# A change to a kernel

A Trainium2 kernel in Tile. Each change is traced through the code before it is run; then its result is given, and at the end why.

## The inputs

From the reference program:

~~~python
D_MODEL = 1024
BATCH = 1
SEQ = 512
DEPTH = 1
CHUNK = 64
POOL_WIDTH = D_MODEL // 2
POOL_GROUPS = 4
POOL_GROUP_DIM = POOL_WIDTH // POOL_GROUPS
POOL_WINDOWS = (2, 4, 8, 16)
CONV_WIDTH = D_MODEL // 2
CONV_K = 31
D_FF = 4 * D_MODEL
IN_COLS = POOL_WIDTH + 2 * CONV_WIDTH + 2 * D_MODEL
EPS = 1e-6
DEPTH_2 = 2
N_A_LAYERS = DEPTH_2 // 2
N_B_LAYERS = DEPTH_2 - N_A_LAYERS
A_HEADS = 8
A_DK = 128
A_DV = 128
A_CONV = 4
A_CHUNK = 64
A_QK = A_HEADS * A_DK
A_V = A_HEADS * A_DV
A_IN = 2 * A_QK + 2 * A_V + 2 * A_HEADS
B_HEADS = 16
B_KV_HEADS = 4
B_GROUP = B_HEADS // B_KV_HEADS
B_DH = 64
B_WINDOW = 128
B_BLOCK = 128
FFN_DIM = 2816
FFN_CONV = 3
_drawn_inputs = setup_inputs
def setup_inputs(seed=0):
    out = dict(first_inputs(seed))
    for name, value in second_inputs(seed + 1).items():
        if name != "x":
            out[name + "_2"] = value
    return out
def setup_inputs(seed=0):
    import zlib
    import numpy as np
    out = dict(_drawn_inputs(seed))
    spreads = {}
    factors = {'conv_ln_b': 5.376,
     'a_onorm_2': 3.128,
     'kv_norm_2': 4.917,
     'kv_b_2': 5.575,
     'b_norm_2': 8.0,
     'b_b_q_2': 8.0,
     'b_b_o_2': 14.699,
     'f_conv_b_2': 4.492,
     'b_sinks_2': 8.0}
    for name, (base, spread) in spreads.items():
        noise = np.random.default_rng([zlib.crc32(name.encode()), seed]).standard_normal(out[name].shape)
        drawn = base * np.exp(spread * noise) if base else spread * noise
        out[name] = __import__('jax').numpy.asarray(drawn.astype(out[name].dtype))
    for name, factor in factors.items():
        out[name] = (out[name] * factor).astype(out[name].dtype)
    return out
~~~

## The kernel

This version passes the check below. Parts that the changes do not touch are left out, as marked.

~~~python
from contextlib import ExitStack
from itertools import chain, islice
import numpy as np
import concourse.bass as bass
import concourse.tile as tile
from concourse import mybir
from concourse._compat import with_exitstack
F32 = mybir.dt.float32
F32R = mybir.dt.float32r
I32 = mybir.dt.int32
AF = mybir.ActivationFunctionType
ALU = mybir.AluOpType
PSUM = bass.MemoryType.PSUM
P = 128
S = 512
D = 1024
NT = D // P
NB = S // P
Q = 32
ROWS = Q + 8
EPS = 1e-6
CONV_K = 31
WINDOWS = (2, 4, 8, 16)
FH = 2816
NH = FH // P
HEADS = 8
NEG = -1.0e30
def _stream(w, order=None):
    k, m = w.shape[0] // P, w.shape[1] // P
    t = w.reshape(k, P, m, P).transpose(2, 0, 1, 3)
    if order is not None:
        t = t[np.asarray(order)]
    t = t.reshape(k * m // 8, 8, P, P).transpose(0, 2, 1, 3)
    return np.ascontiguousarray(t.reshape(k * m // 8, P, 8 * P))
def _col(v):
    return v.reshape(-1, P).T
def _taps(w):
    k, c = w.shape
    return w.reshape(k, c // P, P).transpose(2, 1, 0).reshape(P, -1)
EARLY = 12
W_IN_ORDER = [c for j in range(4) for c in (4 + j, 8 + j)] + [
    c for j in range(8) for c in (12 + j, 20 + j)]
W_IN_ORDER[8 + EARLY:8 + EARLY] = range(4)
A_IN_ORDER = [c for h in range(8) for c in (8 + h, h, 16 + h)] + list(range(24, 32))
F_UP_ORDER = [c for j in range(NH) for c in (j, NH + j)]
O_PHASES = 16, 32
O_ORDER = [(m, k) for m in range(NT) for k in range(4)] + [(m, k) for k in range(4, NT) for m in range(3)] + [
    (m, k) for m in range(3, NT) for k in range(4, NT)]
HALVES = slice(0, S // 2), slice(S // 2, S)
SPLIT = 24
AHEAD = 7
VECS = {}
NA, NBB = 14, 7
XLEAD = 1
SD = 6, 11, 14
GROUP = 4
STAGES = ("mixer1", "mlp1", "delta", "ffn0", "attn", "ffn1", "final")
def _pack(i):
    f = {k: np.asarray(v) for k, v in i.items()}
    vecs = {
        "pool_scale": _col(f["pool_scale"][0]),
        "conv_w": _taps(f["conv_w"][0]),
        "conv_b": _col(f["conv_b"][0]),
        "ln_g": _col(f["conv_ln_g"][0]),
        "ln_b": _col(f["conv_ln_b"][0]),
        "g_mix_post": _col(f["norm_mix_post"][0]),
        "g_mlp_pre": _col(f["norm_mlp_pre"][0]),
        "g_mlp_post": _col(f["norm_mlp_post"][0]),
        "a_norm": _col(f["a_norm_2"][0]),
        "a_conv": _taps(f["a_conv_w_2"][0]),
        "a_onorm": _col(f["a_onorm_2"][0]),
        "kv_norm": _col(f["kv_norm_2"]),
        "kv_bk": _col(f["kv_b_2"][:256]),
        "b_norm": _col(f["b_norm_2"][0]),
        "bq": _col(_qperm(f["b_b_q_2"][0])),
        "bo": _col(f["b_b_o_2"][0]),
        "f_norm0": _col(f["f_norm_2"][0]),
        "f_norm1": _col(f["f_norm_2"][1]),
        "f_conv0": _taps(f["f_conv_w_2"][0]),
        "f_conv1": _taps(f["f_conv_w_2"][1]),
        "f_b0": _col(f["f_conv_b_2"][0]),
        "f_b1": _col(f["f_conv_b_2"][1]),
        "final": _col(f["final_norm_2"]),
    }
    o = 0
    for k, v in vecs.items():
        VECS[k] = (o, v.shape[1])
        o += v.shape[1]
    a = {"vecs": np.ascontiguousarray(np.concatenate(list(vecs.values()), axis=1))}
    a["first"] = np.ascontiguousarray(_col(f["norm_mix_pre"][0]))
    a["xT"] = np.ascontiguousarray(f["x"][0].T.reshape(NT, P, S))
    a["w_in"] = _stream(f["w_in"][0], W_IN_ORDER)
    a["pool_w"] = np.ascontiguousarray(f["pool_w"][0].transpose(1, 0, 2).reshape(P, 4 * P))
    a["w_pool_out"] = _stream(f["w_pool_out"][0])
    a["w_conv_out"] = _stream(f["w_conv_out"][0])
    a["w_o"] = _stream(f["w_o"][0])
    a["w_up"] = _stream(f["w_up"][0])
    wd = f["w_down"][0]
    a["w_down0"] = _stream(wd[:2048])
    a["w_down1"] = _stream(wd[2048:])
    cnt = np.zeros((P, 64), np.float32)
    for g, w in enumerate(WINDOWS):
        cnt[:, g * 16:g * 16 + w] = 1.0 / np.arange(1, w + 1, dtype=np.float32)
    a["cnt"] = cnt
    a["ident"] = np.eye(P, dtype=np.float32)
    w = f["a_w_in_2"][0]
    a["a_w_in"] = _stream(w[:, :4096], A_IN_ORDER)
    ba = np.zeros((D, P), np.float32)
    ba[:, :16] = w[:, 4096:]
    a["a_w_ba"] = _stream(ba)
    a["a_rows"] = np.ascontiguousarray(np.broadcast_to(
        np.concatenate([f["a_A_log_2"][0], f["a_dt_bias_2"][0]])[None], (P, 16)))
    wo = f["a_w_out_2"][0]
    a["a_w_out0"] = _stream(wo[:D // 2])
    a["a_w_out1"] = _stream(wo[D // 2:])
    for n in range(2):
        a[f"f_up{n}"] = _stream(f["f_w_up_2"][n], F_UP_ORDER)
        a[f"f_down{n}"] = _stream(f["f_w_down_2"][n])
    a["kw"] = _stream(f["kv_w_2"][:, :256])
    a["vw"] = np.ascontiguousarray(f["kv_w_2"][:, 256:].reshape(2, 4, P, 256).transpose(0, 2, 1, 3).reshape(2, P, 1024))
    a["vb"] = np.ascontiguousarray(np.broadcast_to(f["kv_b_2"][None, 256:], (P, 256)))
    a["wq"] = _stream(_qperm(f["b_w_q_2"][0]))
    a["wo"] = _stream(np.concatenate([_qperm(f["b_w_o_2"][0].T).T[k * P:k * P + P, m * P:m * P + P]
                                      for m, k in O_ORDER], axis=1))
    so = _qperm(np.repeat(f["b_sinks_2"][0], 64))[::64]
    a["sinks"] = np.ascontiguousarray(np.broadcast_to(so[None], (P, 16)))
    dist = np.arange(P)[:, None] + P - np.arange(2 * P)[None, :]
    a["dist"] = np.where((dist >= 0) & (dist < P), -dist, NEG).astype(np.float32)
    i = np.arange(P)
    a["tri"] = (i[:, None] <= i[None, :]).astype(np.float32)
    a["negtri"] = np.where(i[:, None] <= i[None, :], 0.0, NEG).astype(np.float32)
    return a
def _qperm(w):
    idx = []
    for base in (0, 8):
        for j in range(4):
            for h in (base + j, base + 4 + j):
                idx.extend(range(h * 64, h * 64 + 64))
    return w[..., np.asarray(idx)]
class OutProj:
    LEAD = 3
    def __init__(self, net, src, xs, done):
        self.net, self.xs, self.done, self.k = net, xs, done, 0
        self.kt = len(xs)
        self.st = net.stream(src, self.kt)
        self.ps = None
    def grow(self, aux=0):
        self.ps = [self.net.acc() for _ in range(self.LEAD)] + [self.net.aux() for _ in range(aux)]
    def head(self, upto):
        if self.ps is None:
            self.grow()
        while self.k < upto:
            for m, ps in enumerate(self.ps):
                self.net.mm3(ps, self.st(m, self.k), self.xs[self.k], self.k == 0, self.k == self.kt - 1)
                yield
            self.k += 1
    def rest(self):
        for _ in self.head(self.kt):
            pass
        for m, ps in enumerate(self.ps):
            self.done(m, ps)
        for m in range(len(self.ps), NT):
            self.done(m, self.net.lin(self.st, m, self.xs))
class Net:
    def __init__(self, ctx, tc, a, out, stages):
        self.tc, self.nc, self.a, self.out, self.stages = tc, tc.nc, a, out, stages
        e = ctx.enter_context
        self.cp = e(tc.tile_pool(name="cp", bufs=1))
        self.wp = e(tc.tile_pool(name="wp", bufs=3))
        self.xp = e(tc.tile_pool(name="xp", bufs=NT))
        self.hp = e(tc.tile_pool(name="hp", bufs=52))
        self.ctx = ctx
        self.tp = e(tc.tile_pool(name="tp", bufs=6))
        self.sp = e(tc.tile_pool(name="sp", bufs=12))
        self.dp = e(tc.tile_pool(name="dp", bufs=4, space=bass.MemoryType.DRAM))
# ... lines 176 to 180 left out
    def name(self, s):
        self.n += 1
        return f"{s}{self.n}"
    def const(self, src, dt=F32):
        t = self.cp.tile(list(src.shape), dt, name=self.name("c"))
        self.nc.sync.dma_start(out=t, in_=src)
        return t
    def hconst(self, src):
        t = self.hid()[:, :src.shape[1]]
        self.nc.sync.dma_start(out=t, in_=src)
        return t
    def hid(self, dt=F32):
        return self.hp.tile([P, S], dt, tag="hid", name=self.name("h"))
    def tmp(self, dt=F32):
        return self.tp.tile([P, S], dt, tag="tmp", name=self.name("t"))
    def small(self, w=NB):
        return self.sp.tile([P, w], F32, tag="sm", name=self.name("s"))
    def acc(self):
        return self.ps.tile([P, S], F32, tag="mm", name=self.name("m"))
    def aux(self):
        return self.pa.tile([P, S], F32, tag="aux", name=self.name("a"))
    def vec(self, name, j=0):
        if name is None:
            return self.first[:, j:j + 1]
        o, _ = VECS[name]
        return self.vecs[:, o + j:o + j + 1]
    def weights(self, src, cols=8 * P):
        nc = self.nc
        raw = self.wp.tile([P, 8 * P], F32, tag="wr", name=self.name("wr"), bufs=3)[:, :cols]
        wh = self.wp.tile([P, 8 * P], F32R, tag="wh", name=self.name("wh"))[:, :cols]
        wl = self.wp.tile([P, 8 * P], F32R, tag="wl", name=self.name("wl"))[:, :cols]
        p = self.tc.cur_priority
        self.marks.append(p)
        with self.tc.high_priority(offset=p - self.marks[max(0, len(self.marks) - self.lead)]):
            nc.sync.dma_start(out=raw, in_=src)
            nc.scalar.copy(out=wh, in_=raw)
            nc.vector.tensor_tensor(out=wl, in0=raw, in1=wh.bitcast(F32), op=ALU.subtract)
        return wh, wl
    def later(self, step):
        p = self.tc.cur_priority
        self.slot = max(self.slot, p) + step
        return self.tc.high_priority(offset=p - self.slot)
    def stream(self, src, kt, units=()):
        units = dict(enumerate(units))
        def block(m, k):
            b = m * kt + k
            u, o = divmod(b, 8)
            if u not in units:
                units[u] = self.weights(src[u])
            wh, wl = units[u]
            return wh[:, o * P:(o + 1) * P], wl[:, o * P:(o + 1) * P]
        return block
    def mm3(self, ps, w, x, start, stop):
        nc = self.nc
        nc.tensor.matmul(ps, lhsT=w[0], rhs=x[0], start=start, stop=False)
        nc.tensor.matmul(ps, lhsT=w[0], rhs=x[1], start=False, stop=False)
        nc.tensor.matmul(ps, lhsT=w[1], rhs=x[0], start=False, stop=stop)
    def lin_steps(self, st, m, xs, done):
        ps = self.acc()
        n = len(xs)
        for k in range(n):
            self.mm3(ps, st(m, k), xs[k], k == 0, k == n - 1)
            if k == n - 1:
                done(ps)
            yield
    def lin(self, st, m, xs):
        got = []
        for _ in self.lin_steps(st, m, xs, got.append):
            pass
        return got[0]
    @staticmethod
    def weave(*jobs):
        jobs = [[g, n, 0] for g, n in jobs]
        while jobs:
            j = min(jobs, key=lambda t: (t[2] + 0.5) / t[1])
            j[2] += 1
            if next(j[0], jobs) is jobs:
                jobs.remove(j)
    def split(self, src, hi, lo, scale=None):
        nc = self.nc
        if scale is None:
            nc.scalar.copy(out=hi, in_=src)
            nc.vector.tensor_tensor(out=lo, in0=src, in1=hi.bitcast(F32), op=ALU.subtract)
        else:
            nc.scalar.activation(out=hi, in_=src, func=AF.Copy, scale=scale)
            nc.vector.scalar_tensor_tensor(out=lo, in0=src, scalar=scale, in1=hi.bitcast(F32),
                                           op0=ALU.mult, op1=ALU.subtract)
        return hi, lo
    def xsplit(self, k, src, scale):
        hi = self.xp.tile([P, S], F32R, tag="xh", name=self.name("xh"))
        lo = self.xp.tile([P, S], F32R, tag="xl", name=self.name("xl"))
        return self.split(src, hi, lo, scale)
    def hsplit(self, src, scale=None):
        return self.split(src, self.hid(F32R), self.hid(F32R), scale)
    def rsqrt(self, v, e=None):
        nc = self.nc
        y, t = self.small(v.shape[1]), self.small(v.shape[1])
        nc.vector.tensor_scalar(out=y.bitcast(I32), in0=v.bitcast(I32), scalar1=-0.5,
                                scalar2=float(0x5F3759DF), op0=ALU.mult, op1=ALU.add)
        for _ in range(3):
            if e is None:
# ... lines 282 to 290 left out
    def colsum(self, x):
        ps = self.aux()
        for b in range(NB):
            self.nc.tensor.matmul(ps[:, b:b + 1], lhsT=x[:, b * P:(b + 1) * P], rhs=self.ones[:, 0:1],
                                  start=True, stop=True)
        return ps[:, :NB]
    def bcast(self, y, copy=True):
        nc = self.nc
        dg = self.tmp()
        for b in range(NB):
            nc.vector.tensor_scalar(out=dg[:, b * P:(b + 1) * P], in0=self.ident, scalar1=y[:, b:b + 1],
                                    scalar2=None, op0=ALU.mult)
        ps = self.aux()
        nc.tensor.matmul(ps, lhsT=self.ones, rhs=dg, start=True, stop=True)
        if not copy:
            return ps
        R = self.tp.tile([P, S], F32, tag="R", name=self.name("R"), bufs=2)
        nc.scalar.copy(out=R, in_=ps)
        return R
    def sumsq(self, acc, src):
        nc = self.nc
        if acc is None:
            acc = self.tp.tile([P, S], F32, tag="sq", name=self.name("sq"), bufs=2)
            nc.scalar.activation(out=acc, in_=src, func=AF.Square)
            return acc
        t = self.tmp()
        nc.scalar.activation(out=t, in_=src, func=AF.Square)
        nc.vector.tensor_tensor(out=acc, in0=acc, in1=t, op=ALU.add)
        return acc
    def rms(self, acc, n, copy=True):
        v = self.small()
        self.nc.vector.tensor_scalar(out=v, in0=self.colsum(acc), scalar1=1.0 / n, scalar2=EPS,
                                     op0=ALU.mult, op1=ALU.add)
        y = self.rsqrt(v)
        return y, self.bcast(y, copy)
    def setup(self):
        nc, a = self.nc, self.a
        self.vecs = self.cp.tile(list(a["vecs"].shape), F32, name="vecs")
        self.x = [self.hid() for _ in range(NT)]
        self.first = self.cp.tile([P, NT], F32, name="first")
        nc.sync.dma_start(out=self.first, in_=a["first"])
        self.ahead = self.weights(a["w_in"][0])
        for k in range(NT):
            nc.sync.dma_start(out=self.x[k], in_=a["xT"][k])
            if k == XLEAD:
                self.marks = [self.tc.cur_priority] * self.lead
        nc.sync.dma_start(out=self.vecs, in_=a["vecs"])
        self.ident = self.const(a["ident"])
        self.cnt = self.const(a["cnt"])
        self.ones = self.cp.tile([P, P], F32, name="ones")
        nc.gpsimd.memset(self.ones, 1.0)
    def prenorm(self, gain):
        sq, xs = None, []
        for k in range(NT):
            xs.append(self.xsplit(k, self.x[k], self.vec(gain, k)))
        for k in range(NT):
            sq = self.sumsq(sq, self.x[k])
        return xs, self.rms(sq, D)
    def lin_split(self, st, kt, xs, done):
        blocks = [(m, k) for m in range(NT) for k in range(kt)]
        mixed = blocks[-SPLIT][0] if blocks[-SPLIT][1] else None
        ps = {}
        def step(m, k, c):
            key = m, c.start if m == mixed else 0
            if key not in ps:
                ps[key] = self.acc()
            x = xs[k]
            self.mm3(ps[key][:, c], st(m, k), (x[0][:, c], x[1][:, c]), k == 0, k == kt - 1)
            if k == kt - 1:
                done(m, ps[key], c)
        for m, k in blocks[:-SPLIT]:
            for c in HALVES if m == mixed else (slice(0, S),):
                step(m, k, c)
        for c in HALVES:
# ... lines 365 to 367 left out
    def fold(self, sq, src, c, first):
        nc = self.nc
        if first:
            nc.scalar.activation(out=sq[:, c], in_=src, func=AF.Square)
            return
        t = self.tmp()
        nc.scalar.activation(out=t[:, c], in_=src, func=AF.Square)
        nc.vector.tensor_tensor(out=sq[:, c], in0=sq[:, c], in1=t[:, c], op=ALU.add)
    def half_rms(self, sq, i):
        nc = self.nc
        ps, h = self.aux(), S // 2
        for j in range(2):
            nc.tensor.matmul(ps[:, j:j + 1], lhsT=self.blk(sq, 2 * i + j), rhs=self.ones[:, 0:1],
                             start=True, stop=True)
        v = self.small(2)
        nc.vector.tensor_scalar(out=v, in0=ps[:, 0:2], scalar1=1.0 / D, scalar2=EPS, op0=ALU.mult, op1=ALU.add)
        y = self.rsqrt(v)
        dg = self.tmp()
        for j in range(2):
            nc.vector.tensor_scalar(out=self.blk(dg, j), in0=self.ident, scalar1=y[:, j:j + 1], scalar2=None,
                                    op0=ALU.mult)
        nc.tensor.matmul(ps[:, h:], lhsT=self.ones, rhs=dg[:, :h], start=True, stop=True)
        return ps[:, h:]
    def begin(self, gain, heads=()):
# ... lines 392 to 397 left out
        R = []
        next(steps)
        for i in range(2):
            next(steps, None)
            R.append(self.half_rms(sq, i))
        xs = [(self.xp.tile([P, S], F32R, tag="xh", name=self.name("xh")),
               self.xp.tile([P, S], F32R, tag="xl", name=self.name("xl"))) for _ in range(NT)] if gain else []
        pss = [self.acc() for _ in heads]
        for i, c in enumerate(HALVES):
            for k in range(NT):
# ... lines 408 to 410 left out
                if gain:
                    hi, lo = self.split(x, xs[k][0][:, c], xs[k][1][:, c], self.vec(gain, k))
                    for (st, m), ps in zip(heads, pss):
                        self.mm3(ps[:, c], st(m, k), (hi, lo), k == 0, k == NT - 1)
        if not gain:
            return
# ... lines 417 to 420 left out
    def mixer1(self):
        nc, a = self.nc, self.a
        xs, (_, R) = self.prenorm(None)
# ... lines 424 to 442 left out
        def gate(j):
            pg = self.lin(st, 8 + j + (4 if j >= EARLY else 0), xs)
            t = self.hid()
            nc.vector.tensor_tensor(out=t, in0=pg, in1=R, op=ALU.mult)
            nc.scalar.activation(out=t, in_=t, func=AF.Sigmoid)
            gates.append(t)
# ... lines 449 to 473 left out
        M = self.aux()
# ... lines 475 to 499 left out
        sq = self.tp.tile([P, S], F32, tag="sq", name=self.name("sq"), bufs=2)
        ys = [self.hid() for _ in range(NT)]
        def done(m, ps, c):
            self.fold(sq, ps[:, c], c, m == 0)
            nc.scalar.activation(out=ys[m][:, c], in_=ps[:, c], func=AF.Copy, scale=self.vec("g_mix_post", m))
        self.carry = self.lin_split(st, NT, merged, done), sq, ys
    def mlp1(self):
        nc, a = self.nc, self.a
        st = self.stream(a["w_up"], NT)
        xs, (_, R), pss = self.begin("g_mlp_pre", [(st, m) for m in range(3)])
# ... lines 510 to 524 left out
        sq = self.tp.tile([P, S], F32, tag="sq", name=self.name("sq"), bufs=2)
        def done(m, ps, c):
            t = part[m][:, c]
            nc.vector.tensor_tensor(out=t, in0=ps[:, c], in1=t, op=ALU.add)
            self.fold(sq, t, c, m == 0)
            nc.scalar.activation(out=t, in_=t, func=AF.Copy, scale=self.vec("g_mlp_post", m))
# ... lines 531 to 533 left out
    def sized(self, w, tag, bufs, dt=F32):
        return self.sp.tile([P, w], dt, tag=tag, name=self.name(tag), bufs=bufs)
    def conv4(self, ps, R, c, u=None):
# ... lines 537 to 547 left out
        return out
    def blk(self, t, b):
        return t[:, b * P:(b + 1) * P]
    def transpose4(self, src):
        ps = self.aux()
        for b in range(NB):
            self.nc.tensor.transpose(self.blk(ps, b), self.blk(src, b), self.ident)
        return ps
    def c4(self, t):
        return t[:, :P].rearrange("p (b c) -> p b c", c=Q)
    def quads(self):
        for q in range(0, P, Q):
            yield slice(q, q + Q)
    def mm4(self, lhs, rhs, k=slice(0, P), m=slice(0, P), n=slice(0, P)):
        ps = self.aux()
        o = slice(0, m.stop - m.start)
        for b in range(NB):
            self.nc.tensor.matmul(self.blk(ps, b)[o, n], lhsT=self.blk(lhs, b)[k, m], rhs=self.blk(rhs, b)[k, n],
                                  start=True, stop=True)
        return ps
    def rep(self, t, p=slice(0, P)):
        return t[p].unsqueeze(1).to_broadcast([p.stop - p.start, NB, t.shape[1]])
    def v4(self, t):
        return t[:, :S].rearrange("p (b c) -> p b c", c=P)
    def spill(self, t):
        d = self.dp.tile([P, S], F32, tag="spill", name=self.name("spill"), bufs=8)
        self.nc.sync.dma_start(out=d, in_=t)
        return d
    def unspill(self, d):
        t = self.hid()
        self.nc.sync.dma_start(out=t, in_=d)
        return t
    def delta_scalars(self, ps, y):
        nc, a = self.nc, self.a
        V, A = nc.vector, nc.scalar
        col = lambda n: self.cp.tile([P, NB, n], F32, name=self.name("d"))
# ... lines 584 to 590 left out
        V.tensor_scalar(out=t, in0=ba[:, :, 0:8], scalar1=-1.0, scalar2=80.0, op0=ALU.mult, op1=ALU.min)
        A.activation(out=t, in_=t, func=AF.Exp)
        V.tensor_scalar(out=t, in0=t, scalar1=1.0, scalar2=None, op0=ALU.add)
        V.reciprocal(out=beta, in_=t)
        rows = self.const(a["a_rows"])
        na = self.cp.tile([P, 8], F32, name="na")
        A.activation(out=na, in_=rows[:, 0:8], func=AF.Exp)
        yield
        z, e, u, c, sp = col(8), col(8), col(8), col(8), col(8)
        V.tensor_tensor(out=z, in0=ba[:, :, 8:16], in1=self.rep(rows[:, 8:16]), op=ALU.add)
        A.activation(out=e, in_=z, func=AF.Abs)
        A.activation(out=e, in_=e, func=AF.Exp, scale=-1.0)
        V.tensor_scalar(out=u, in0=e, scalar1=1.0, scalar2=None, op0=ALU.add)
        V.scalar_tensor_tensor(out=c, in0=u, scalar=-1.0, in1=e, op0=ALU.add, op1=ALU.subtract)
        V.reciprocal(out=sp, in_=u)
        V.tensor_tensor(out=c, in0=c, in1=sp, op=ALU.mult)
        A.activation(out=u, in_=u, func=AF.Ln)
        V.scalar_tensor_tensor(out=sp, in0=z, scalar=0.0, in1=u, op0=ALU.max, op1=ALU.add)
        V.tensor_tensor(out=sp, in0=sp, in1=c, op=ALU.subtract)
        g = col(8)
        V.scalar_tensor_tensor(out=g, in0=sp, scalar=-1.0, in1=self.rep(na), op0=ALU.mult, op1=ALU.mult)
        yield
        ps = self.aux()
# ... lines 614 to 621 left out
        A.activation(out=egl, in_=gl, func=AF.Exp)
        A.activation(out=egc, in_=gc, func=AF.Exp)
        V.tensor_tensor(out=ekl, in0=gl, in1=gc, op=ALU.subtract)
        A.activation(out=ekl, in_=ekl, func=AF.Exp)
        V.tensor_scalar(out=neg, in0=egc, scalar1=-1.0, scalar2=None, op0=ALU.mult)
# ... lines 627 to 632 left out
        A.copy(out=rows[0:ROWS], in_=pr[0:ROWS])
        lo = slice(Q, ROWS)
        V.tensor_tensor(out=rows[lo], in0=pr[lo], in1=rows[lo].bitcast(F32), op=ALU.subtract)
        ngc = col(8)
        V.tensor_scalar(out=ngc, in0=gc, scalar1=-1.0, scalar2=None, op0=ALU.mult)
        self.d = dict(ngc=ngc, beta=beta, egc=egc, ekl=ekl, egl=egl, neg=neg, rows=rows)
    def decay(self, h):
        pg = self.aux()
        self.nc.tensor.matmul(pg, lhsT=self.blk(self.sel[h // 4], h % 4), rhs=self.d["rows"], start=True, stop=False)
        self.nc.tensor.matmul(pg, lhsT=self.identr, rhs=self.negtri, start=False, stop=True)
        E = self.hid()
        for b in range(NB):
            self.nc.scalar.activation(out=self.blk(E, b), in_=self.blk(pg, b), func=AF.Exp,
                                      bias=self.d["ngc"][:, b, h:h + 1])
        return E
    def delta_fill(self, st, xs, R, start):
        for u in range(start, 3 * HEADS):
            yield from self.lin_steps(st, u, xs, lambda ps, u=u: self.projected(u, ps, R))
        yield from self.delta_gate(st, range(HEADS), xs, R)
    def projected(self, u, ps, R, scaled=None):
        h, i = divmod(u, 3)
        self.heads[h]["kqv"[i]] = self.conv4(ps, R, (8, 0, 16)[i] + h, scaled)
    def delta_a(self, h):
        nc, d, s = self.nc, self.d, self.heads[h]
        V, A = nc.vector, nc.scalar
        yield
        ss, junk = self.small(8), self.tmp()
        pk, kT = self.transpose4(s["k"]), self.hid()
        for b in range(NB):
            A.activation(out=self.blk(junk, b), in_=self.blk(pk, b), func=AF.Square, accum_out=ss[:, b:b + 1])
        A.copy(out=kT, in_=pk)
# ... lines 664 to 668 left out
        V.tensor_scalar(out=v, in0=ss, scalar1=EPS, scalar2=None, op0=ALU.add)
# ... lines 670 to 672 left out
        A.copy(out=vT, in_=self.transpose4(s["v"]))
# ... lines 674 to 685 left out
        E = self.decay(h)
        self.heads[h] = dict(E=E, k=s["k"], kd=kT, vb=vT, q=s["q"], x=x, z=z, rk=rk, rq=r[:, 4:8])
        yield
    def delta_b(self, h):
        nc, s = self.nc, self.heads[h]
        V = nc.vector
        LT, E = self.hid(), s["E"]
# ... lines 693 to 710 left out
    def delta_solve(self, g):
        nc = self.nc
        V = nc.vector
        src, dst = self.scr[g]
        n, m, h = GROUP * 4 * NB, Q // 2, S // Q
        L, W = [self.hid(), self.hid()], self.hid()
# ... lines 717 to 740 left out
        for i in range(2):
            k = slice(i * m // 2, (i + 1) * m // 2)
            nc.scalar.copy(out=L3[i][rows(0), 1], in_=W3[rows(1), k])
            V.tensor_copy(out=L3[i][rows(0), 0], in_=W3[rows(0), k])
            nc.sync.dma_start(out=dst.rearrange("h b d (u j) i -> u (h b d) j i", u=2)[i],
                              in_=L[i][rows(0)].rearrange("p (j i) -> p j i", i=Q))
        TT = self.hid()
# ... lines 748 to 751 left out
    def delta_merge(self, g):
        nc = self.nc
        V, A, T = nc.vector, nc.scalar, nc.tensor
        hs = [self.heads[GROUP * g + i] for i in range(GROUP)]
        n = GROUP * NB
        q = list(self.quads())
        top, bot = slice(0, 64), slice(64, P)
        cq = lambda t: t.rearrange("p (n c) -> p n c", c=Q)
        at = lambda i: (hs[i // NB], i % NB)
        TTc, Tc, M = self.inv[g], self.hid(), self.hid()
        V.transpose(out=Tc, in_=TTc)
# ... lines 763 to 767 left out
        for k, t in enumerate(T64):
            for i in range(2):
                A.copy(out=t[q[i], :, i * Q:(i + 1) * Q], in_=half(Tq[q[i]], k))
        for s in hs:
            s["TT"] = s["LT"]
# ... lines 773 to 775 left out
        for i in range(n):
            s, b = at(i)
            for k in (0, 2):
                T.matmul(p[q[k], i * Q:(i + 1) * Q], lhsT=self.v4(s["LT"])[q[k], b, q[k + 1]], rhs=Tq[q[k], i],
                         start=True, stop=True)
        A.copy(out=M[q[1]], in_=p[q[0]])
        V.tensor_copy(out=M[q[3]], in_=p[q[2]])
        yield
        for i, s in enumerate(hs):
            for d in range(4):
                o, t = s["t4"][q[d], :, q[d]], TTq[q[d], i * NB:(i + 1) * NB]
                if d % 2:
                    A.copy(out=o, in_=t)
                else:
                    V.tensor_copy(out=o, in_=t)
        p, r = self.aux(), self.aux()
        for i in range(n):
            c = slice(i * Q, (i + 1) * Q)
            T.matmul(p[q[0], c], lhsT=TTq[q[1], i], rhs=Mq[q[1], i], start=True, stop=True)
            T.matmul(r[q[2], c], lhsT=Mq[q[3], i], rhs=TTq[q[3], i], start=True, stop=True)
        for k, t in enumerate(T64):
            A.copy(out=t[q[1], :, 0:Q], in_=half(cq(p)[q[0]], k))
        yield
        for i in range(n):
            T.matmul(r[q[0], i * Q:(i + 1) * Q], lhsT=Mq[q[1], i], rhs=TTq[q[1], i], start=True, stop=True)
        for i, s in enumerate(hs):
            for k, f in ((0, A.copy), (2, V.tensor_copy)):
                f(out=s["t4"][q[k], :, q[k + 1]], in_=cq(r)[q[k], i * NB:(i + 1) * NB])
        yield
        c64 = lambda t: t.rearrange("p (n c) -> p n c", c=64)
        Ms = [None] * GROUP
        def left(h, i, p):
            s, b = at(h * NB + i)
            T.matmul(p[top, i], lhsT=self.v4(s["LT"])[top, b, bot], rhs=T64[h // 2][top, i], start=True, stop=True)
        def right(h, i, p):
            s, b = at(h * NB + i)
            T.matmul(p[bot, i], lhsT=Ms[h][bot, i], rhs=s["t4"][bot, b, bot], start=True, stop=True)
        for h in range(0, GROUP + 2, 2):
            pl, pr = (self.aux() if h < GROUP else None), (self.aux() if h else None)
# ... lines 815 to 819 left out
            if h < GROUP:
                M = self.hid()
                A.copy(out=M[bot], in_=pl[top])
                Ms[h] = c64(M)
            if h:
                for i in range(2):
                    V.tensor_copy(out=hs[h - 2 + i]["t4"][top, :, bot], in_=c64(pr)[bot, i * NB:(i + 1) * NB])
            yield
    def delta_c(self, h):
        nc, d, s = self.nc, self.d, self.heads[h]
        V, A = nc.vector, nc.scalar
        O = s["q"]
        state = None
        for n in range(NB):
            B = lambda t: self.blk(s[t], n)
            p = self.aux()
            w = B("vb")
            if n:
                nc.tensor.matmul(p[:, 3 * P:], lhsT=B("k"), rhs=state, start=True, stop=True)
                V.scalar_tensor_tensor(out=w, in0=p[:, 3 * P:], scalar=d["neg"][:, n, h:h + 1], in1=w,
                                       op0=ALU.mult, op1=ALU.add)
                nc.tensor.matmul(p[:, P:2 * P], lhsT=B("q"), rhs=state, start=True, stop=True)
                yield
            nc.tensor.matmul(p[:, 0:P], lhsT=B("TT"), rhs=w, start=True, stop=True)
            A.activation(out=w, in_=p[:, 0:P], func=AF.Copy, scale=s["x"][:, n:n + 1])
            yield
            new = B("kd")
            if n < NB - 1:
                nc.tensor.matmul(p[:, 3 * P:], lhsT=new, rhs=w, start=True, stop=True)
            nc.tensor.matmul(p[:, 2 * P:3 * P], lhsT=B("AT"), rhs=w, start=True, stop=True)
            if n < NB - 1:
                if n:
# ... lines 852 to 855 left out
                state = new
            o = self.blk(O, n)
            A.copy(out=o, in_=p[:, 2 * P:3 * P])
            if n:
                V.scalar_tensor_tensor(out=o, in0=p[:, P:2 * P], scalar=d["egc"][:, n, h:h + 1], in1=o,
                                       op0=ALU.mult, op1=ALU.add)
            yield
    def delta_d(self, h):
        nc, s = self.nc, self.heads[h]
        V, A = nc.vector, nc.scalar
        O = s["q"]
        so, c, t, junk = self.small(), self.small(), self.small(), self.tmp()
        for b in range(NB):
            A.activation(out=self.blk(junk, b), in_=self.blk(O, b), func=AF.Square, accum_out=so[:, b:b + 1])
        V.tensor_scalar(out=c, in0=s["rq"], scalar1=P ** -0.5, scalar2=None, op0=ALU.mult)
        V.tensor_tensor(out=t, in0=c, in1=c, op=ALU.mult)
        V.tensor_tensor(out=t, in0=t, in1=so, op=ALU.mult)
        V.tensor_scalar(out=t, in0=t, scalar1=1.0 / P, scalar2=EPS, op0=ALU.mult, op1=ALU.add)
        r = self.rsqrt(t)
        V.tensor_tensor(out=r, in0=r, in1=c, op=ALU.mult)
        for b in range(NB):
            V.tensor_scalar(out=self.blk(O, b), in0=self.blk(O, b), scalar1=r[:, b:b + 1], scalar2=None, op0=ALU.mult)
        yield
        oT = s["k"]
        A.copy(out=oT, in_=self.transpose4(O))
        yield
        self.heads[h] = oT
    def delta_gate(self, st, hs, xs, R):
        nc = self.nc
        for h in hs:
            def done(ps, h=h):
                g, t = self.tmp(), self.hid()
                nc.vector.tensor_tensor(out=g, in0=ps, in1=R, op=ALU.mult)
                nc.scalar.activation(out=t, in_=g, func=AF.Silu)
                self.gates[h] = t
            yield from self.lin_steps(st, 24 + h, xs, done)
    def delta_begin(self):
        nc, a = self.nc, self.a
        A = nc.scalar
        st = self.stream(a["a_w_in"], NT)
        xs, (y, R), pss = self.begin("a_norm", [(self.stream(a["a_w_ba"], NT), 0), (st, 0), (st, 1)])
        bar = self.hid()
        A.copy(out=bar[0:16, :], in_=pss[0][0:16, :])
        ps = self.aux()
        us = [self.hid() for _ in range(AHEAD)]
        def scaled(u, p):
            nc.vector.tensor_tensor(out=us[u], in0=p, in1=R, op=ALU.mult)
# ... lines 903 to 905 left out
        self.identr = self.cp.tile([P, P], F32R, name="identr")
        A.copy(out=self.identr, in_=self.ident)
        self.sel = [self.hid(F32R) for _ in range(2)]
        for i, t in enumerate(self.sel):
# ... lines 910 to 912 left out
        self.negtri = self.hid(F32R)
        t = self.hconst(a["negtri"])
        for b in range(NB):
            A.copy(out=self.blk(self.negtri, b), in_=t)
        def scalars():
            for b in range(NB):
                nc.tensor.transpose(ps[:, b * 16:(b + 1) * 16], bar[0:16, b * P:(b + 1) * P], self.ident[0:16, 0:16])
            yield from self.delta_scalars(ps, y)
        def more():
            for u in range(2, AHEAD):
                yield from self.lin_steps(st, u, xs, lambda p, u=u: scaled(u, p))
        self.weave((more(), NT * (AHEAD - 2)), (scalars(), 5))
        self.inv = [None] * (HEADS // GROUP)
        self.scr = [[self.dp.tile([GROUP, NB, 4, Q, Q], F32, tag="scr", name=self.name("scr")) for _ in range(2)]
# ... lines 927 to 931 left out
    def delta(self):
        nc, a = self.nc, self.a
        V, A = nc.vector, nc.scalar
        if self.begun is None:
            self.delta_begin()
        st, xs, R = self.begun
        self.gates = [None] * HEADS
        os = [None] * HEADS
        def gated(hs):
            for h in hs:
                t = self.gates[h]
                V.tensor_tensor(out=t, in0=t, in1=self.heads[h], op=ALU.mult)
                os[h] = self.hsplit(t, self.vec("a_onorm"))
                yield
        def done(j, ps):
            V.tensor_tensor(out=self.x[j], in0=ps, in1=self.x[j], op=ALU.add)
        def unit(u):
            if u < 3 * HEADS:
                return self.lin_steps(st, u, xs, lambda ps: self.projected(u, ps, R))
            return self.delta_gate(st, [u - 3 * HEADS], xs, R)
        def first():
            so = self.stream(self.a["a_w_out0"], NT // 2)
            for m in range(NT):
                yield from self.lin_steps(so, m, os[:4], lambda ps, m=m: done(m, ps))
# ... lines 956 to 958 left out
        K = lambda n: (chain(*(unit(next(kqv)) for _ in range(n))), n * NT)
        G = lambda n: (chain(*(unit(next(gate)) for _ in range(n))), n * NT)
        H = lambda n: (islice(half, n), n)
        join = lambda *jobs: (chain(*(j[0] for j in jobs)), sum(j[1] for j in jobs))
        a, b, c = self.delta_a, self.delta_b, self.delta_c
        w = self.weave
        self.x = [self.spill(t) for t in self.x]
        C = lambda h: (c(h), 11)
        D = lambda *hs: (chain(*(self.delta_d(h) for h in hs)), 2 * len(hs))
        A = lambda *jobs: (chain(*jobs), sum(5 if j.__name__ == "delta_a" else 2 for j in jobs))
# ... lines 969 to 998 left out
    def ffn(self, i):
        nc, a = self.nc, self.a
        V, A = nc.vector, nc.scalar
        xs, (_, R) = self.prenorm(f"f_norm{i}")
        st = self.stream(a[f"f_up{i}"], NT)
        hs = []
        def conv3(ps, c, tag):
            u, y = self.tmp(), self.tmp()
            w = [self.vec(f"f_conv{i}", 3 * c + t) for t in range(3)]
            V.tensor_tensor(out=u, in0=ps, in1=R, op=ALU.mult)
            A.activation(out=y, in_=u, func=AF.Identity, scale=w[2], bias=self.vec(f"f_b{i}", c))
            for d in range(1, 3):
                V.scalar_tensor_tensor(out=y[:, d:], in0=u[:, :S - d], scalar=w[2 - d], in1=y[:, d:],
                                       op0=ALU.mult, op1=ALU.add)
            return y
        for j in range(NH):
# ... lines 1015 to 1017 left out
            V.tensor_tensor(out=u, in0=u, in1=g, op=ALU.mult)
            hs.append(self.hsplit(u))
        st = self.stream(a[f"f_down{i}"], NH)
        if i:
            sq = self.tp.tile([P, S], F32, tag="sq", name=self.name("sq"), bufs=2)
            def done(m, ps, c):
                x = self.x[m][:, c]
                V.tensor_tensor(out=x, in0=ps[:, c], in1=x, op=ALU.add)
                self.fold(sq, x, c, m == 0)
            self.carry = self.lin_split(st, NH, hs, done), sq
            return
        for j in range(NT):
            ps = self.lin(st, j, hs)
            V.tensor_tensor(out=self.x[j], in0=ps, in1=self.x[j], op=ALU.add)
    def attn(self):
        nc, a = self.nc, self.a
        V, A, T = nc.vector, nc.scalar, nc.tensor
        kx = [self.hsplit(self.x[k], self.vec("kv_norm", k)) for k in range(NT)]
        xs, (y, R) = self.prenorm("b_norm")
        st = self.stream(a["kw"], NT)
        kT = []
        for j in range(2):
            ps = self.lin(st, j, kx)
            t = self.hid()
            V.tensor_tensor(out=t, in0=ps, in1=R, op=ALU.mult)
            V.tensor_scalar(out=t, in0=t, scalar1=self.vec("kv_bk", j), scalar2=0.125, op0=ALU.add, op1=ALU.mult)
            kT.append(t)
        vb = self.hconst(a["vb"])
        sinks = self.const(a["sinks"])
        dist = self.hconst(a["dist"])
        vw = [self.weights(a["vw"][i]) for i in range(2)]
        v = []
        for b in range(NB):
            ps = self.acc()[:, :256]
            for k in range(NT):
                w = [t[:, (k % 4) * 256:(k % 4 + 1) * 256] for t in vw[k // 4]]
                x0, x1 = self.blk(kx[k][0], b), self.blk(kx[k][1], b)
                T.matmul(ps, lhsT=x0, rhs=w[0], start=k == 0, stop=False)
                T.matmul(ps, lhsT=x0, rhs=w[1], start=False, stop=False)
                T.matmul(ps, lhsT=x1, rhs=w[0], start=False, stop=k == NT - 1)
            t = self.hid()[:, :256]
            V.scalar_tensor_tensor(out=t, in0=ps, scalar=y[:, b:b + 1], in1=vb, op0=ALU.mult, op1=ALU.add)
            v.append(t)
        def bias(i):
            t = self.hid()
            for hh in range(2):
                h = 8 * (i // 4) + (i % 4) + 4 * hh
                A.activation(out=t[:, hh * 256:(hh + 1) * 256], in_=dist, func=AF.Copy,
                             scale=float(np.float32(2.0 ** (-8.0 * (h + 1) / 16))))
            return t
        def keys(t):
            got = []
            for hh in range(2):
                own = slice(64 * hh, 64 * hh + 64)
                hi, lo = self.hid(F32R), self.hid(F32R)
                for r in (slice(0, 64), slice(64, P)):
                    A.copy(out=hi[r], in_=t[own])
                for r in (slice(0, 64), slice(64, P)):
                    V.tensor_tensor(out=lo[r], in0=t[own], in1=hi[own].bitcast(F32), op=ALU.subtract)
                got.append((hi, lo))
            return got
        st = self.stream(a["wq"], NT)
        self.pairs = [None] * NT
        os = [None] * NT
        st_o, ps = self.stream(a["wo"], 1), {}
        def project(lo, hi):
            for b in range(lo, hi):
                m, k = O_ORDER[b]
                if m not in ps:
                    ps[m] = self.acc()
                self.mm3(ps[m], st_o(b, 0), os[k], k % 4 == 0, k % 4 == 3)
                if k == 3:
                    V.scalar_tensor_tensor(out=self.x[m], in0=ps.pop(m), scalar=self.vec("bo", m), in1=self.x[m],
                                           op0=ALU.add, op1=ALU.add)
                if k == 7:
                    V.tensor_tensor(out=self.x[m], in0=ps.pop(m), in1=self.x[m], op=ALU.add)
                yield
        for i in range(NT + 2):
            jobs = []
            if i < NT:
                jobs.append((self.attn_q(st, i, xs, R), 8))
            if 0 <= i - 1 < NT:
                if i % 4 == 1:
                    kk = keys(kT[i // 4])
                jobs.append((self.attn_a(i - 1, kk, bias(i - 1), sinks), NA))
            if 0 <= i - 2 < NT:
                jobs.append((self.attn_b(i - 2, v, os), NBB))
            if i >= NT:
                n = [0, *O_PHASES][i - NT:i - NT + 2]
                jobs.append((project(*n), n[1] - n[0]))
            self.weave(*jobs)
        for _ in project(O_PHASES[-1], len(O_ORDER)):
            pass
    def attn_q(self, st, j, xs, R):
        V, A = self.nc.vector, self.nc.scalar
        def done(ps):
            q, b = self.tmp(), self.vec("bq", j)
            V.tensor_tensor(out=q, in0=ps, in1=R, op=ALU.mult)
            top, bot = slice(0, 64), slice(64, P)
            self.pairs[j] = self.hid(F32R), self.hid(F32R)
            for t, own, other in zip(self.pairs[j], (top, bot), (bot, top)):
                A.activation(out=t[own], in_=q[own], func=AF.Identity, bias=b[own])
                V.scalar_tensor_tensor(out=t[other], in0=q[own], scalar=b[own], in1=t[own].bitcast(F32),
                                       op0=ALU.add, op1=ALU.subtract)
        return self.lin_steps(st, j, xs, done)
    def attn_a(self, j, kt, bias, sinks):
        nc, q = self.nc, self.pairs[j]
        V, A, T = nc.vector, nc.scalar, nc.tensor
        m, den, es = self.small(8), self.small(8), self.small(8)
        s = [self.hid() for _ in range(NB)]
        for b2 in range(0, NB, 2):
            p = [self.aux(), self.aux()]
            for b in (b2, b2 + 1):
                lo = 0 if b else P
                for hh in range(2):
                    for t in range(2):
                        T.matmul(p[hh][:, (b - b2) * 256 + lo:(b - b2) * 256 + 256], lhsT=self.blk(q[hh], b),
                                 rhs=kt[hh][t][:, (b - 1) * P + lo:(b + 1) * P], start=t == 0, stop=t == 1)
            yield
            for b in (b2, b2 + 1):
                lo = 0 if b else P
                for hh in range(2):
                    c = slice(256 * hh + lo, 256 * hh + 256)
                    V.tensor_tensor_reduce(out=s[b][:, c], in0=p[hh][:, (b - b2) * 256 + lo:(b - b2) * 256 + 256],
                                           in1=bias[:, c], scale=1.0, scalar=NEG, op0=ALU.add, op1=ALU.max,
                                           accum_out=m[:, 2 * b + hh:2 * b + hh + 1])
                yield
        sk = sinks[:, 2 * j:2 * j + 2].unsqueeze(1).to_broadcast([P, NB, 2])
        m4, e4 = (t.rearrange("p (b c) -> p b c", c=2) for t in (m, es))
        V.tensor_tensor(out=m4, in0=m4, in1=sk, op=ALU.max)
        V.tensor_tensor(out=e4, in0=sk, in1=m4, op=ALU.subtract)
        V.tensor_scalar(out=m, in0=m, scalar1=-1.0, scalar2=None, op0=ALU.mult)
        A.activation(out=es, in_=es, func=AF.Exp)
        yield
        for b in range(NB):
            lo = 0 if b else P
            for hh in range(2):
                i = 2 * b + hh
                c = slice(256 * hh + lo, 256 * hh + 256)
                A.activation(out=s[b][:, c], in_=s[b][:, c], func=AF.Exp, bias=m[:, i:i + 1],
                             accum_out=den[:, i:i + 1])
            yield
        V.tensor_tensor(out=den, in0=den, in1=es, op=ALU.add)
        V.reciprocal(out=den, in_=den)
        for b in range(NB):
            lo = 0 if b else P
            for hh in range(2):
                r, t = den[:, 2 * b + hh:2 * b + hh + 1], s[b][:, 256 * hh + lo:256 * hh + 256]
                if not b:
                    A.activation(out=t, in_=t, func=AF.Copy, scale=r)
                else:
                    V.tensor_scalar(out=t, in0=t, scalar1=r, scalar2=None, op0=ALU.mult)
            if b % 2:
                yield
        self.pairs[j] = s
    def attn_b(self, j, v, os):
        nc = self.nc
        V, A, T = nc.vector, nc.scalar, nc.tensor
        s = self.pairs[j]
        po = self.aux()
        w = self.tp.tile([P, 2, 2 * NB - 1, P], F32, tag="pT", name=self.name("pT"), bufs=1)
        def turn(b):
            pt = self.aux()
            p4 = pt.rearrange("p (h k c) -> p h k c", h=2, k=2)
            lo = 0 if b else 1
            for hh in range(2):
                for kb in range(lo, 2):
                    T.transpose(p4[:, hh, kb], s[b][:, 256 * hh + P * kb:256 * hh + P * kb + P], self.ident)
            A.copy(out=w[:, :, 2 * b - 1 + lo:2 * b + 1], in_=p4[:, :, lo:])
        def values(b):
            n = 2 if b < NB - 1 else 1
            for hh in range(2):
                kv = 2 * (j // 4) + hh
                T.matmul(po[64 * hh:64 * hh + 64, b * P:(b + n) * P], lhsT=v[b][:, kv * 64:kv * 64 + 64],
                         rhs=w[:, hh, 2 * b:2 * b + n], start=b == 0, stop=b == NB - 1)
        for b in range(NB):
            turn(b)
            yield
        yield
        for b in (0, 2, 1, 3):
            values(b)
        yield
        os[j] = self.hsplit(po)
        yield
    def ffn0(self):
        self.ffn(0)
    def ffn1(self):
        self.ffn(1)
    def final(self):
# ... lines 1207 to 1210 left out
        for i, c in enumerate(HALVES):
            next(steps, None)
            R = self.half_rms(sq, i)
            for k in range(0, NT, 4):
                t = self.wp.tile([P, 8 * P], F32, tag="wr", name=self.name("o"), bufs=3)
                t = t.rearrange("p (k s) -> p k s", s=S // 2)
                for j in range(4):
                    nc.vector.scalar_tensor_tensor(out=t[:, j], in0=self.x[k + j][:, c], scalar=self.vec("final", k + j),
                                                   in1=R, op0=ALU.mult, op1=ALU.mult)
                    if j % 2:
                        nc.sync.dma_start(out=self.out[k + j - 1:k + j + 1, :, c].rearrange("k p s -> p k s"),
                                          in_=t[:, j - 1:j + 1])
    def run(self):
        self.setup()
        for group in (("mixer1", "mlp1"), ("delta",), ("ffn0",), ("attn",), ("ffn1", "final")):
# ... lines 1226 to 1229 left out
            pool = self.tc.tile_pool
# ... lines 1231 to 1240 left out
def net(ctx: ExitStack, tc: tile.TileContext, a, out, stages=STAGES):
    Net(ctx, tc, a, out, stages).run()
def kernel(**inputs):
# ... lines 1244 to 1248 left out
    for name, v in packed.items():
        arrays["in_" + name] = v
        aps[name] = nc.dram_tensor("in_" + name, v.shape, mybir.dt.from_np(v.dtype), kind="ExternalInput").ap()
    out = nc.dram_tensor("out_0", (NT, P, S), F32, kind="ExternalOutput").ap()
    with tile.TileContext(nc) as tc:
        net(tc, aps, out)
    r = run_bass_kernel_spmd(nc, [arrays], core_ids=[0])
    got = r.results[0]["out_0"]
    return np.ascontiguousarray(got.reshape(D, S).T).reshape(1, S, D)
~~~

## The check

Each version is built for the chip and then run in the instruction-level simulator with its race detector on. The run must end, and the outputs must be finite and agree with the reference within bounds. A version can fail by a data race, a semaphore race, a deadlock, NaN or inf, wrong values, a read of memory that it has not written, or a refusal by the build. The simulator fills memory that was never written with NaN and refuses most reads of bytes that still belong to an earlier tile. Tile gives a tile its slot at its first write; tiles of one tag take their slots in the order in which the code first writes them, while other ready work may be reordered; a deadlock over slots is found when the kernel is built.

## Change 1, to the kernel above

~~~diff
--- before.py
+++ after.py
@@ -55,6 +55,8 @@
 SD = 6, 11, 14
 GROUP = 4
 STAGES = ("mixer1", "mlp1", "delta", "ffn0", "attn", "ffn1", "final")
+def _exponent(j, hh):
+    return 4 * (j // 4) + j % 4 // 2 + 2 * hh
 def _pack(i):
     f = {k: np.asarray(v) for k, v in i.items()}
     vecs = {
@@ -102,6 +104,7 @@
     for g, w in enumerate(WINDOWS):
         cnt[:, g * 16:g * 16 + w] = 1.0 / np.arange(1, w + 1, dtype=np.float32)
     a["cnt"] = cnt
+    a["pow"] = np.repeat(2.0 ** np.array([[_exponent(j, n) for j in range(NT)] for n in range(2)]), 64, 0).astype(np.float32)
     a["ident"] = np.eye(P, dtype=np.float32)
     w = f["a_w_in_2"][0]
     a["a_w_in"] = _stream(w[:, :4096], A_IN_ORDER)
@@ -1058,24 +1061,13 @@
             t = self.hid()[:, :256]
             V.scalar_tensor_tensor(out=t, in0=ps, scalar=y[:, b:b + 1], in1=vb, op0=ALU.mult, op1=ALU.add)
             v.append(t)
-        def bias(i):
-            t = self.hid()
-            for hh in range(2):
-                h = 8 * (i // 4) + (i % 4) + 4 * hh
-                A.activation(out=t[:, hh * 256:(hh + 1) * 256], in_=dist, func=AF.Copy,
-                             scale=float(np.float32(2.0 ** (-8.0 * (h + 1) / 16))))
-            return t
-        def keys(t):
-            got = []
-            for hh in range(2):
-                own = slice(64 * hh, 64 * hh + 64)
-                hi, lo = self.hid(F32R), self.hid(F32R)
-                for r in (slice(0, 64), slice(64, P)):
-                    A.copy(out=hi[r], in_=t[own])
-                for r in (slice(0, 64), slice(64, P)):
-                    V.tensor_tensor(out=lo[r], in0=t[own], in1=hi[own].bitcast(F32), op=ALU.subtract)
-                got.append((hi, lo))
-            return got
+        base = self.hid()
+        for n in range(2):
+            A.activation(out=base[:, n * 256:(n + 1) * 256], in_=dist, func=AF.Copy,
+                         scale=float(np.float32(2.0 ** (-8.0 * (n + 1) / 16))))
+        self.pow = self.hconst(a["pow"])
+        self.bq = self.small(NT)
+        V.tensor_tensor(out=self.bq, in0=self.pow, in1=self.vecs[:, VECS["bq"][0]:VECS["bq"][0] + NT], op=ALU.mult)
         st = self.stream(a["wq"], NT)
         self.pairs = [None] * NT
         os = [None] * NT
@@ -1097,9 +1089,7 @@
             if i < NT:
                 jobs.append((self.attn_q(st, i, xs, R), 8))
             if 0 <= i - 1 < NT:
-                if i % 4 == 1:
-                    kk = keys(kT[i // 4])
-                jobs.append((self.attn_a(i - 1, kk, bias(i - 1), sinks), NA))
+                jobs.append((self.attn_a(i - 1, kT[(i - 1) // 4], base[:, (i - 1) % 2 * 256:(i - 1) % 2 * 256 + 256], sinks), NA))
             if 0 <= i - 2 < NT:
                 jobs.append((self.attn_b(i - 2, v, os), NBB))
             if i >= NT:
@@ -1111,14 +1101,10 @@
     def attn_q(self, st, j, xs, R):
         V, A = self.nc.vector, self.nc.scalar
         def done(ps):
-            q, b = self.tmp(), self.vec("bq", j)
-            V.tensor_tensor(out=q, in0=ps, in1=R, op=ALU.mult)
-            top, bot = slice(0, 64), slice(64, P)
-            self.pairs[j] = self.hid(F32R), self.hid(F32R)
-            for t, own, other in zip(self.pairs[j], (top, bot), (bot, top)):
-                A.activation(out=t[own], in_=q[own], func=AF.Identity, bias=b[own])
-                V.scalar_tensor_tensor(out=t[other], in0=q[own], scalar=b[own], in1=t[own].bitcast(F32),
-                                       op0=ALU.add, op1=ALU.subtract)
+            q, b = self.tmp(), self.bq[:, j:j + 1]
+            V.scalar_tensor_tensor(out=q, in0=ps, scalar=self.pow[:, j:j + 1], in1=R, op0=ALU.mult, op1=ALU.mult)
+            self.pairs[j] = self.hid()
+            A.activation(out=self.pairs[j], in_=q, func=AF.Identity, bias=b)
         return self.lin_steps(st, j, xs, done)
     def attn_a(self, j, kt, bias, sinks):
         nc, q = self.nc, self.pairs[j]
@@ -1130,16 +1116,16 @@
             for b in (b2, b2 + 1):
                 lo = 0 if b else P
                 for hh in range(2):
-                    for t in range(2):
-                        T.matmul(p[hh][:, (b - b2) * 256 + lo:(b - b2) * 256 + 256], lhsT=self.blk(q[hh], b),
-                                 rhs=kt[hh][t][:, (b - 1) * P + lo:(b + 1) * P], start=t == 0, stop=t == 1)
+                    r = slice(64 * hh, 64 * hh + 64)
+                    T.matmul(p[hh][:, (b - b2) * 256 + lo:(b - b2) * 256 + 256], lhsT=self.blk(q, b)[r],
+                             rhs=kt[r, (b - 1) * P + lo:(b + 1) * P], start=True, stop=True)
             yield
             for b in (b2, b2 + 1):
                 lo = 0 if b else P
                 for hh in range(2):
                     c = slice(256 * hh + lo, 256 * hh + 256)
                     V.tensor_tensor_reduce(out=s[b][:, c], in0=p[hh][:, (b - b2) * 256 + lo:(b - b2) * 256 + 256],
-                                           in1=bias[:, c], scale=1.0, scalar=NEG, op0=ALU.add, op1=ALU.max,
+                                           in1=bias[:, lo:], scale=2.0 ** -_exponent(j, hh), scalar=NEG, op0=ALU.add, op1=ALU.max,
                                            accum_out=m[:, 2 * b + hh:2 * b + hh + 1])
                 yield
         sk = sinks[:, 2 * j:2 * j + 2].unsqueeze(1).to_broadcast([P, NB, 2])
~~~

### Trace

1. The diff, hunk by hunk.
- `_exponent(j, hh)`: host helper.
- `a["pow"]`: a new [128, 8] fp32 input, rows 0-63 for hh=0, rows 64-127 for hh=1.
- `attn`: `bias` and `keys` are removed. Added: `base` (tag "hid", [128, 512]), `self.pow` (tag "hid", through `hconst`), `self.bq` (tag "sm", `small(NT)`), one VectorE multiply.
- Loop: `attn_a` receives `kT[(i-1)//4]` and a 256-column half of `base`.
- `attn_q`: q is scaled by `pow[:, j]`; `pairs[j]` becomes one F32 "hid" tile.
- `attn_a`: one K=64 matmul per (b, hh) on partitions `r`; the reduce takes `bias[:, lo:]` and a scale `2**-_exponent`.

2. Do the slopes come out the same? The old slope for head h = 8*(j//4) + j%4 + 4*hh is 2^(-(h+1)/2). The new one is 2^(-(j%2+1)/2) * 2^(-e).
- j=0, hh=0: h=0, old exponent -0.5; new -0.5 - 0.
- j=1, hh=1: h=5, old -3; new -1 - 2 = -3.
- j=2, hh=0: h=2, old -1.5; e=1, new -1.5.
- j=7, hh=1: h=15, old -8; e=4+1+2=7, new -1 - 7 = -8.
All four agree. q carries 2^e on both terms (`pow*ps*R` and `pow*bq`). If the reduce forms (in0 + in1) * scale, the result is qk + slope*dist as before. The Trainium skill does not say where that `scale` applies; this stays open. Masked entries reach at least 1e30 * 0.5 * 2^-7, still enough for Exp to give 0.

3. Shape of `pow`. The array is [2, 8]; `np.repeat(..., 64, 0)` gives [128, 8], float32 after the cast. `hconst` slices `hid()[:, :8]` and one DMA writes all 8 columns on all partitions. `bq` in `vecs` is `_col` of 1024 values, 8 columns, equal to NT. The multiply into `self.bq` has two SBUF inputs, both starting at partition 0. Every column `self.bq[:, j:j+1]`, j=0..7, is written before its read.

4. `base`. n=0 writes columns 0:256, n=1 writes 256:512, from the [128, 256] `dist`. `bias[:, lo:]` is 128 wide for b=0 (lo=128) and 256 wide otherwise, matching `c` and the PSUM slice. Widths agree.

5. The new matmuls. `self.blk(q, b)[r]` is [64, 128] and `kt[r, ...]` starts on the same partition, 0 or 64, as the Trainium skill (TensorE: Matmul & The Clock Gate) requires of the row position. Both operands are F32. Do two row tiles write one bank? The Trainium skill (PSUM — Partial Sum Buffer) forbids that at the same time. hh=0 writes `p[0]`, hh=1 writes `p[1]`, two live `aux()` tiles of [128, 512] fp32, a bank each. Within `p[hh]` every write comes from the same row tile. Each matmul has `start=True, stop=True`, so the second b clears bits and leaves the first b's data. For b=0 the rhs columns are (−1)*128+128 = 0 to 128; for b=3, 256 to 512. `kT[j//4]` is index 0 for j=0..3, 1 for j=4..7; the old `kT[i//4]` at i=1 and i=5 gave the same. No bank conflict arises here.

6. "hid" pressure. `base` and `pow` hold 2 of 52 slots through the loop; the four `keys` tiles, the per-j `bias` tile and one of each q pair are gone. `kT` stays live longer, 2 tiles. The total falls. The removed blocks carried only data dependencies on their own tiles.

7. "sm" pressure. `self.sp` has `bufs=12`, and `small` passes no other `bufs`. `self.bq` is last read in `attn_q(7)` at i=7. Tiles of tag "sm" first written after it: `m`, `es`, `den` per `attn_a`. `attn_b`, `attn_q` and `project` take none. By the end of i=7, `attn_a(0..6)` have taken 21 tiles, more than 12. Does some tile have to wait for the slot of `bq`? With a strict ring, the 12th tile after `bq` (`den` of `attn_a(3)`, i=4) would land on it.

8. The ring assumption of step 7 needs testing. Tile gives a slot at the first write, from whichever slots of the tag are free, not by a fixed rotation. So the count is of live tiles. At the loop: `bq` (1), plus `m`, `den`, `es` of an `attn_a` (3). `y` of `prenorm` is last read in the `v` loop, and rsqrt's `v` and `t` end with `rms`. Each `attn_a(j)` finishes with its three tiles inside its own `weave`, and depends on `attn_q(j)`, which needs only `bq`, "tmp", "hid" and `acc`. Overlap of neighbouring trips gives 1 + 6 = 7 of 12. `attn_a(j)` writes `m`, `es`, `den` in order and needs three slots. No cycle forms. Tiles held from earlier stages (`rk`, `rq`, `x`, `z` of `delta_a`, partly left out) have their last printed reads in `delta_c` and `delta_d`. The passing code already keeps a long-lived "sm" reader such as `y`, but the closing fact is the live count above.

9. Tile width. `small(8)` is already used in `attn_a`, so the tag's slot size does not grow. No `cp` constant is added, so SBUF space is unchanged. `kernel` declares every entry of `packed` by its loop, so `a["pow"]` exists.

10. `attn_q.done`. `scalar_tensor_tensor` has one PSUM input `ps`, `R` in SBUF (`rms` with `copy=True`), and an SBUF pointer scalar from partition 0; fp32 throughout. The ScalarE `Identity` with a [128, 1] bias writes all of `pairs[j]`. `attn_a(j)` runs at i=j+1; its generator body reads `self.pairs[j]` at first `next`, after `done` ran in trip j: the job yields NT=8 times and `done` fires before the last yield. The order holds.

11. The open point of step 2. If `scale` multiplied only in0, the score would be qk + base*dist with slope 0.707 or 0.5 for every head, wrong for all but j=0,1 with hh=0. The operand list reads in0 `op0` in1, then `scale`, then the reduction `op1` with `scalar=NEG` as its seed; `scale` follows the pair, which fits (in0 + in1) * scale. The maximum must be taken of the scaled value; were it taken unscaled, the softmax shift would differ. The Trainium skill does not say. Powers of two scale exactly, so under the natural reading rounding is unchanged, and a plain fp32 matmul replaces the hi/lo split at comparable precision.

12. Weighing. No fault is certain on any schedule. The possible ones, ranked: a slot deadlock on "sm" from the long life of `self.bq`, closed by free-slot assignment and a live count of at most about 7 against `bufs=12`; wrong values if `scale` is not applied to the sum. The riskiest new access is the pair of row-tile matmuls at partitions 0 and 64, closed by `p = [self.aux(), self.aux()]`. The forecast is that this version passes.

Verdict before the run: it passes the check (chance of passing: 77 in 100).

### Result

The version passed the check. It also gave the right result on a Trainium2 chip.

## Why change 1 passed

A near version failed with a data race:

~~~text
PsumBankConflict: PSUM bank conflict (core 0): PE WRITE(a1966_11496) and the earlier PE WRITE(a1966_11496) both use PSUM bank 4, partitions 0-31, and nothing orders them: the earlier instruction is PE instruction #6285 and engine PE is only synchronized with PE instructions through #6276. PSUM collision: two Tensor Engine matmuls from different row tiles (stationary operands at SBUF partitions 0 and 64, tiling mode 64x128) write the same PSUM bank quadrant (partitions 0-127 and 0-127) without ordering. The PE array runs different row tiles of one tiling mode concurrently; on trn2 this is NRT error 1004 (PSUM_COLLISION) at 4 or more fp32 columns per matmul and silently wrong sums at 1-2 colum [cut]
~~~

From that version to this one:

~~~diff
--- before.py
+++ after.py
@@ -1118,5 +1118,5 @@
                 for hh in range(2):
                     r = slice(64 * hh, 64 * hh + 64)
-                    T.matmul(p[b - b2][:, 256 * hh + lo:256 * hh + 256], lhsT=self.blk(q, b)[r],
+                    T.matmul(p[hh][:, (b - b2) * 256 + lo:(b - b2) * 256 + 256], lhsT=self.blk(q, b)[r],
                              rhs=kt[r, (b - 1) * P + lo:(b + 1) * P], start=True, stop=True)
             yield
@@ -1125,5 +1125,5 @@
                 for hh in range(2):
                     c = slice(256 * hh + lo, 256 * hh + 256)
-                    V.tensor_tensor_reduce(out=s[b][:, c], in0=p[b - b2][:, c],
+                    V.tensor_tensor_reduce(out=s[b][:, c], in0=p[hh][:, (b - b2) * 256 + lo:(b - b2) * 256 + 256],
                                            in1=bias[:, lo:], scale=2.0 ** -_exponent(j, hh), scalar=NEG, op0=ALU.add, op1=ALU.max,
                                            accum_out=m[:, 2 * b + hh:2 * b + hh + 1])
~~~

The change replaces the full-height hi/lo score matmuls with K=64 ones: `lhsT=self.blk(q, b)[r]` starts at SBUF partition 0 for hh=0 and at 64 for hh=1. These are two row tiles, issued back to back by `for hh in range(2)`. The rule comes from the Trainium skill (PSUM — Partial Sum Buffer): different row tiles must not write one bank at the same time, and the hardware raises a collision error rather than stalling.

The destination `p[hh][:, (b - b2) * 256 + lo:(b - b2) * 256 + 256]`, with `p = [self.aux(), self.aux()]`, keeps this right. Each [128, 512] fp32 tile is 2 KiB per partition, one bank, and within a tile all writers share one row tile.

The near version wrote `p[b - b2][:, 256 * hh + lo:256 * hh + 256]`, so hh=0 and hh=1 land in different column halves of one tile. The message names two unordered PE writes to the single tile `a1966_11496`, bank 4, with stationary operands at partitions 0 and 64: likely the hh=0 and hh=1 matmuls of one b. Message and skill page agree on error 1004 at 4 or more columns; these writes are 128 or 256 wide. The near version on the chip: not run. The reduce's `in0` only follows the layout.

The trace in hindsight. The forecast was right. Step 5 decided it: "hh=0 writes `p[0]`, hh=1 writes `p[1]`", the indexing the near version broke. Step 2 holds, its bound on masked entries included. Step 8 is false in details that do not touch the verdict: `attn_q` also draws weight tiles through `st`, so it does not need only `bq`, "tmp", "hid" and `acc`; and `rk` and `z` have no printed read in `delta_c` or `delta_d`. Its count also rested on left-out lines of `rsqrt` and `delta_a`. Step 11 rested on a guess about `scale`. The correct result, also on the chip, settles that the scale acts on the sum of `in0` and `in1`; the successful build settles the slot doubt over `self.bq`.

To carry over. When a change turns full-height matmuls into ones whose operands start at different SBUF partitions (0 and 64) and that write the same PSUM partitions, check that each row tile writes its own PSUM tile, or that a wait or an explicit drain orders them; separate column ranges of one bank do not keep them apart.
